# A change to a kernel

A Trainium2 kernel in Tile for eight cores. Each change is traced through the code before it is run; then its result is given, and at the end why.

## The inputs

From the reference program:

~~~python
D_MODEL = 1024
BATCH = 1
SEQ = 256
DEPTH = 2
HG_HEADS = 4
HG_DK = 128
HG_DV = 128
HG_WIDTH = HG_HEADS * HG_DV
HG_CHUNK = 64
DA_HEADS = 4
DA_HEAD_DIM = 64
DA_V_DIM = 2 * DA_HEAD_DIM
DA_WIDTH = DA_HEADS * DA_V_DIM
Q_BLOCK = 128
D_FF = 2816
N_EXPERTS = 8
TOP_K = 2
D_FF_EXPERT = 3584
N_DENSE = (DEPTH + 1) // 2
N_MOE = DEPTH // 2
ADA_CHUNKS = 6
EPS = 1e-6
IN_SIZES = (HG_HEADS * HG_DK, HG_HEADS * HG_DK, HG_WIDTH, HG_WIDTH,
            DA_HEADS * 2 * DA_HEAD_DIM, DA_HEADS * 2 * DA_HEAD_DIM, DA_WIDTH,
            D_MODEL, D_MODEL)
D_IN = sum(IN_SIZES)
kernel_name = "hybrid_hgrn2_diffattn_moe_adaln"
_drawn_inputs = setup_float32
def setup_float32(seed: int = 0) -> dict:
    key = jax.random.key(0)
    ks = jax.random.split(key, 24)
    f32 = jnp.float32
    D = D_MODEL
    def nrm(k, shape, scale):
        return jax.random.normal(k, shape, f32) * scale
    def gain(k, shape):
        return 1.0 + 0.05 * jax.random.normal(k, shape, f32)
    return {
        "x": nrm(ks[0], (BATCH, SEQ, D), 1.0),
        "c": nrm(ks[1], (BATCH, D), 1.0),
        "ada_w": nrm(ks[2], (DEPTH, D, ADA_CHUNKS * D), 0.5 * D ** -0.5),
        "ada_b": nrm(ks[3], (DEPTH, ADA_CHUNKS * D), 0.02),
        "norm_mix_g": gain(ks[4], (DEPTH, D)),
        "norm_ffn_g": gain(ks[5], (DEPTH, D)),
        "w_in": nrm(ks[6], (DEPTH, D, D_IN), D ** -0.5),
        "hgrn_lb_logits": nrm(ks[7], (DEPTH, HG_HEADS * HG_DK), 0.5),
        "hgrn_norm_g": gain(ks[8], (DEPTH, HG_DV)),
        "da_qnorm_g": gain(ks[9], (DEPTH, DA_HEAD_DIM)),
        "da_knorm_g": gain(ks[10], (DEPTH, DA_HEAD_DIM)),
        "da_lambda": nrm(ks[11], (DEPTH, 4, DA_HEAD_DIM), 0.1),
        "da_subln_g": gain(ks[12], (DEPTH, DA_V_DIM)),
        "w_branch_a": nrm(ks[13], (DEPTH, HG_WIDTH, D), HG_WIDTH ** -0.5),
        "w_branch_b": nrm(ks[14], (DEPTH, DA_WIDTH, D), DA_WIDTH ** -0.5),
        "w_out": nrm(ks[15], (DEPTH, D, D), D ** -0.5),
        "ffn_w1": nrm(ks[16], (N_DENSE, D, D_FF), D ** -0.5),
        "ffn_w3": nrm(ks[17], (N_DENSE, D, D_FF), D ** -0.5),
        "ffn_w2": nrm(ks[18], (N_DENSE, D_FF, D), D_FF ** -0.5),
        "moe_router": nrm(ks[19], (N_MOE, D, N_EXPERTS), D ** -0.5),
        "moe_w1": nrm(ks[20], (N_MOE, N_EXPERTS, D, D_FF_EXPERT), D ** -0.5),
        "moe_w3": nrm(ks[21], (N_MOE, N_EXPERTS, D, D_FF_EXPERT), D ** -0.5),
        "moe_w2": nrm(ks[22], (N_MOE, N_EXPERTS, D_FF_EXPERT, D), D_FF_EXPERT ** -0.5),
    }
def setup_float32(seed=0):
    import zlib
    import numpy as np
    out = dict(_drawn_inputs(seed))
    spreads = {}
    factors = {'hgrn_norm_g': 4.492,
     'da_qnorm_g': 5.262,
     'da_knorm_g': 4.406,
     'da_lambda': 2.669,
     'da_subln_g': 4.607}
    for name, (base, spread) in spreads.items():
        noise = np.random.default_rng([zlib.crc32(name.encode()), seed]).standard_normal(out[name].shape)
        drawn = base * np.exp(spread * noise) if base else spread * noise
        out[name] = __import__('jax').numpy.asarray(drawn.astype(out[name].dtype))
    for name, factor in factors.items():
        out[name] = (out[name] * factor).astype(out[name].dtype)
    return out
def setup_inputs():
    return {k: jnp.asarray(v).astype(jnp.bfloat16) for k, v in setup_float32(0).items()}
~~~

## The kernel

This version passes the check below. Parts that the changes do not touch are left out, as marked.

~~~python
import math
import numpy as np
import ml_dtypes
import concourse.bass as bass
from concourse import mybir
G8 = [list(range(8))]
BF = mybir.dt.bfloat16
FH = mybir.dt.float16
F32 = mybir.dt.float32
I32 = mybir.dt.int32
A = mybir.ActivationFunctionType
O = mybir.AluOpType
X = mybir.AxisListType.X
CORES = ("core_a", "core_b", "hbm")
EPS = 1e-6
NEG = -1e30
LV = [256, 128, 64, 32, 16, 8, 4, 2]
RING = 15
SET_LN = "natural_log_exp_and_others"
SET_SILU = "silu_and_others"
def input_shard_spec():
    return {
# ... lines 23 to 61 left out
def kernel(tc, ins, outs):
    nc = tc.nc
    V, S, P, T = nc.vector, nc.scalar, nc.gpsimd, nc.tensor
# ... lines 65 to 69 left out
    with tc.sbuf_pool(name="cst", bufs=1) as cst, \
# ... lines 71 to 74 left out
        def psum(dt=F32):
            return pp.tile([128, 512 if dt == F32 else 1024], dt, name="psb", tag="psb")
        warm_tile = ppw.tile([128, 512], F32, name="warm")
        keep = tc.keep_in_program_order
        def warm(n, marker=None, prev=None):
            for i in range(n):
                m = keep(T.matmul(warm_tile[:], cB[:, 0:128], cB[:, 0:512], start=True, stop=True))
                if i == 0 and prev is not None:
                    order_only(m, prev)
                if i == 0 and marker is not None:
                    after(m, marker)
        def after(inst, marker):
            if marker is not None:
                tc.add_manual_dep(inst.ins, marker.ins.name, mybir.DependencyInfo(mybir.DependencyClass.Sync, mybir.DependencyReason.DATA),
                                  reason="weight stream pacing")
        acts, pend = [], []
        def order_only(inst, prev):
            tc.add_manual_dep(inst.ins, prev.ins.name, mybir.DependencyInfo(mybir.DependencyClass.NoSync, mybir.DependencyReason.SCHED_ONLY),
                              reason="activation table order")
        def act(*a, **kw):
            inst = S.activation(*a, **kw)
            for p in pend:
                order_only(inst, p)
            acts.append(inst)
            if len(acts) > 3:
                pend.clear()
            return inst
        def table(name):
            inst = S.preload_act_table_set(name)
            for p in acts[-10:]:
                order_only(inst, p)
            acts.clear()
            pend[:] = [inst]
# ... lines 108 to 110 left out
        def done(*keys):
            consumed.update(keys)
        def ring(key):
            if key not in ring_tiles:
                order.append(key)
                ring_tiles[key] = rg.tile([128, 4096], BF, name="ring", tag="ring")
            return ring_tiles[key]
        def kp(ap):
            return ap.rearrange("(k p) c -> p k c", p=128)
        def view(key, n, c, off=0):
            return ring(key)[:, off:off + n * c].rearrange("p (k c) -> p k c", c=c)
        pieces = []
        def piece(key, off, n, c, src, parts=128):
            pieces.append((key, off, n, c, src, parts))
        def add_ada(l):
            src = kp(ins["ada_w"][l])
            for h in range(2):
                piece(f"ada{l}{h}", 0, 4, 768, src[:, 4 * h:4 * h + 4])
        def add_win(l):
            src = kp(ins["w_in"][l])
            base = (pid % 4) * 128 + (pid // 4) * 2048
            for j in (1, 0, 2, 3):
                piece(f"wA{l}", 1024 * j, 8, 128, src[:, :, bass.ds(base + 512 * j, 128)])
            for j in range(2):
                piece(f"wB{l}", 1024 * j, 8, 128, src[:, :, bass.ds(pid * 128 + 3584 + 1024 * j, 128)])
        def add_out(l):
            piece(f"wB{l}", 2048, 4, 128, kp(ins["w_branch_a"][l]))
            piece(f"wB{l}", 2560, 4, 128, kp(ins["w_branch_b"][l]))
            piece(f"wB{l}", 3072, 8, 128, ins["w_out"][l].rearrange("(p k) c -> p k c", k=8))
        def add_gu(c):
            for nm, w in (("g", "moe_w1"), ("u", "moe_w3")):
                for h in range(4):
                    piece(f"{nm}{c}", 1024 * h, 2, 512, kp(ins[w][0, 0])[:, 2 * h:2 * h + 2, 512 * c:512 * c + 512])
# ... lines 144 to 160 left out
        def stream(us, marker=None):
            while ptr[0] < len(pieces):
                key, off, k, c, src, parts = pieces[ptr[0]]
                us -= k * max(c * 2, 512) * parts / 360e3
                if us < 0 or key not in ring_tiles and len(order) >= RING and order[len(order) - RING] not in consumed:
                    return
                ptr[0] += 1
                dst = view(key, k, c, off)
                if parts < 128:
                    dst = dst[0:parts]
                after(nc.sync.dma_start(out=dst, in_=src), marker)
        table(SET_LN)
        crow = cst.tile([8, 128], BF, name="crow")
        rows = cst.tile([128, 128], BF, name="rows")
        V.memset(rows[:], 0.0)
        cB = cst.tile([128, 708], BF, name="cB")
        cP = cst.tile([128, 392], BF, name="cP")
# ... lines 178 to 180 left out
        R_AB, R_NM, R_NF, R_HG, R_SL, R_LB, R_QN, R_KN, R_LV = 8, 20, 36, 52, 54, 56, 58, 60, 62
# ... lines 182 to 186 left out
        xt = xe.tile([128, 2, 1024], BF, name="xt")
        nc.sync.dma_start(out=xt[:], in_=ins["x"][0].rearrange("(t p) d -> p t d", p=128))
        xo = xe.tile([128, 2, 128], BF, name="xo")
        nc.scalar.dma_start(out=cP[:], in_=tb_p[bass.ds(pid, 1)].rearrange("o p c -> (o p) c"))
        rows2 = cst.tile([128, 128], BF, name="rows2")
# ... lines 192 to 195 left out
        for R_, nm in ((R_QN, "da_qnorm_g"), (R_KN, "da_knorm_g")):
            nc.gpsimd.dma_start(out=rows2[R_:R_ + 2, :].rearrange("l (h d) -> l h d", h=2),
                                in_=ins[nm][:, :].unsqueeze(1).broadcast_to([2, 2, 64]))
        nc.gpsimd.dma_start(out=rows2[62:70, 0:64], in_=ins["da_lambda"].rearrange("l a d -> (l a) d"))
        rt = cst.tile([128, 8], BF, name="rt")
# ... lines 201 to 208 left out
        onest = cst.tile([128, 128], BF, name="onest")
        P.memset(onest[:], 1.0)
        ones = onest[:]
        onesf = cst.tile([128, 256], F32, name="onesf")
        P.memset(onesf[:], 1.0)
        epst = cst.tile([128, 1], F32, name="epst")
        V.memset(epst[:], EPS)
        idh = cst.tile([128, 128], FH, name="idh")
        V.tensor_copy(idh[:], ident)
        cF = cst.tile([128, 128], F32, name="cF")
        P.tensor_copy(cF[:], ident)
        vec = cst.tile([128, 128], F32, name="vec")
        ps = psum(dt=BF)
        T.transpose(ps[:, 0:8], crow[:], ident[0:8, 0:8])
        tmp = cst.tile([128, 4, 8], F32, name="cst_tmp")
        V.tensor_copy(tmp[:, 3], ps[:, 0:8])
        act(tmp[:, 0], tmp[:, 3], A.Exp, scale=-1.0)
        V.tensor_scalar(tmp[:, 1], tmp[:, 0], 1e18, 1.0, O.min, O.add)
        V.reciprocal(tmp[:, 2], tmp[:, 1])
        cs = cst.tile([128, 8], FH, name="cs")
        V.tensor_tensor(cs[:], tmp[:, 3], tmp[:, 2], O.mult)
        ps = psum(dt=BF)
        T.transpose(ps[:, 0:128], rows[:], ident)
        V.tensor_copy(vec[:, 8:52], ps[:, 8:52])
        onehot = cst.tile([128, 8], F32, name="onehot")
        agt = {}
        for n, sh, dt in (("ada0", [128, 8, 6], F32), ("ada1", [128, 8, 6], F32), ("o", [128, 8, 256], FH), ("y", [128, 8, 256], FH),
                          ("x", [128, 8, 154], F32), ("f", [128, 8, 256], BF)):
            agt[n] = wk.tile(sh, dt, name="ag_" + n)
        agv = {n: agt[n][:] for n in ("ada0", "ada1", "o", "y", "f")}
        agv["x"] = agt["x"][:, :, 0:130]
        agv["r"] = agt["x"][:]
        for t in range(2):
            agv[f"m{t}"] = agt["f"][:].rearrange("p r f -> p (r f)")[:, 1024 * t:1024 * t + 1024].rearrange("p (r c) -> p r c", r=8)
            agv[f"z{t}"] = agt["o"][:].bitcast(BF).rearrange("p r f -> p (r f)")[:, 1024 * t:1024 * t + 1024]
        nsem = 15
        with tc.collective(replica_groups=G8, shared_outs=[t[:] for t in agt.values()], sems=nsem) as cc:
            sem_i = [0]
            pace = [None]
            def gather(name, src, repeat="R p f -> S p R f", rearrange=None, sizes=None):
                sem = cc.sems[sem_i[0]]
                sem_i[0] += 1
                dst = agv[name]
                if rearrange:
                    inc = cc.remote_dma_broadcast_einops(dst, src, remote_sem=sem, rearrange=rearrange)
                else:
                    inc = cc.remote_dma_broadcast_einops(dst, src, remote_sem=sem, repeat=repeat, sizes=sizes)
                cc.wait_inc(sem, inc, acquire=[dst])
                return dst
            def ada_layer(l, hook=None):
                ps = psum()
                for h in range(2):
                    for j in range(6):
                        for k in range(4):
                            keep(T.matmul(ps[:, 6 * h + j:6 * h + j + 1], view(f"ada{l}{h}", 4, 768)[:, k, 128 * j:128 * j + 128],
                                          cs[:, 4 * h + k:4 * h + k + 1], start=k == 0, stop=k == 3))
                done(f"ada{l}0", f"ada{l}1")
                mine = wk.tile([128, 6], F32, name="ada_m", tag=f"ada_m{l}")
                adb = wk.tile([128, 6], F32, name="ada_b", tag=f"ada_b{l}")
                V.tensor_tensor(adb[:], ps[:, 0:6], vec[:, R_AB + 6 * l:R_AB + 6 * l + 6], O.add)
                pace[0] = V.tensor_tensor(mine[:], ps[:, 6:12], adb[:], O.add)
                full = gather(f"ada{l}", mine[:])
                hook and hook(cc.last_trigger)
                fv = full.rearrange("p r j -> p (r j)").rearrange("p (c k) -> p c k", k=8)
                res = cst.tile([128, 2, 8], F32, name=f"adaA{l}")
                V.scalar_tensor_tensor(res[:, 0], fv[:, 1], 1.0, vec[:, R_NM + 8 * l:R_NM + 8 * l + 8], O.add, O.mult)
                V.scalar_tensor_tensor(res[:, 1], fv[:, 4], 1.0, vec[:, R_NF + 8 * l:R_NF + 8 * l + 8], O.add, O.mult)
                shb = cst.tile([128, 2, 8], FH, name=f"shb{l}")
                V.tensor_copy(shb[:], fv[:, 0:4:3])
                own_t = cst.tile([128, 5, 8], F32, name=f"ownt{l}")
                oh = onehot[:].unsqueeze(1).broadcast_to([128, 2, 8])
                own_ops = [V.tensor_tensor(own_t[:, 0:2], res[:], oh, O.mult),
                           V.tensor_tensor(own_t[:, 2:4], fv[:, 2:6:3], oh, O.mult),
                           V.tensor_tensor(own_t[:, 4], fv[:, 3], onehot[:], O.mult)]
                own = cst.tile([128, 5], F32, name=f"own{l}")
                V.tensor_reduce(own[:], own_t[:], X, O.add)
                return dict(fv=fv, a=res, shb=shb, own=own, own_ops=own_ops)
            def start_rest(trig):
                trig = pace[0]
                order_only(V.tensor_copy(onehot[:], cP[:, 0:8]), trig)
                stream(11.8, trig)
                after(nc.sync.dma_start(out=xo[:], in_=ins["x"][0].rearrange("(t p) d -> p t d", p=128)[:, :, bass.ds(pid * 128, 128)]), trig)
                stream(10, trig)
            AD0 = ada_layer(0, start_rest)
            AD = {0: AD0}
            ps = psum(dt=BF)
            keep(T.transpose(ps[:, 0:128], rows2[:], ident))
            vec2 = V.tensor_copy(vec[:, 52:128], ps[:, 52:128])
            xsq = xe.tile([128, 2, 1024], BF, name="xsq")
            st = xe.tile([128, 4], F32, name="st")
            act(xsq[:, 0], xt[:, 0], A.Square, accum_out=st[:, 0:1])
            m = V.scalar_tensor_tensor(xsq[:, 1], xt[:, 1], 1.0, xt[:, 1], O.mult, O.mult, accum_out=st[:, 1:2])
            order_only(m, pace[0])
            order_only(vec2, m)
            act(st[:, 2:4], st[:, 0:2], A.Ln, scale=1.0 / 1024, bias=epst[:])
            act(st[:, 2:4], st[:, 2:4], A.Exp, scale=-0.5)
            xn = xe.tile([128, 2, 1024], FH, name="xn")
            for t in range(2):
                V.tensor_scalar(xn[:, t], xt[:, t], st[:, 2 + t:3 + t], None, O.mult)
            hT = xe.tile([128, 8, 256], FH, name="hT")
            warm(5)
            pts = [psum(dt=FH) for _ in range(3)]
            def hcol(k):
                b = 2 if k == 4 else k // 4
                o0 = 0 if k == 4 else 256 * (k % 4)
                return pts[b][:, o0:o0 + 256]
            for k in (0, 1, 5, 2, 6, 3, 7, 4):
                for t in range(2):
                    keep(T.transpose(hcol(k)[:, 128 * t:128 * t + 128], xn[:, t, 128 * k:128 * k + 128], idh[:]))
            warm(2)
            for k in (0, 5, 1, 6, 2, 7, 3, 4):
                pv = hcol(k)
                if k >= 5:
                    act(hT[:, k], pv, A.Identity, scale=AD0["a"][:, 0, k:k + 1], bias=AD0["fv"][:, 0, k:k + 1])
                else:
                    last = V.tensor_scalar(hT[:, k], pv, AD0["a"][:, 0, k:k + 1], AD0["fv"][:, 0, k:k + 1], O.mult, O.add)
            for m in AD0["own_ops"]:
                order_only(m, last)
            lamp = cst.tile([128, 4], F32, name="lamp")
            lams = cst.tile([128, 4], F32, name="lams")
            nlam = cst.tile([128, 2], F32, name="nlam")
            gq = cst.tile([128, 2], F32, name="gq")
            gsl = cst.tile([128, 2], F32, name="gsl")
            lb = cst.tile([128, 4], F32, name="lb")
            lnp = cst.tile([128, 1], F32, name="lnp")
            lam_init = [0.8 - 0.6 * math.exp(-0.3 * l) for l in range(2)]
            def small_vectors():
                lvv = vec[:, R_LV:R_LV + 8].rearrange("p (l b) -> p l b", b=2)
                V.tensor_tensor(lamp[:], lvv[:, :, 0], lvv[:, :, 1], O.mult)
                lampb = cst.tile([128, 2, 4], BF, name="lampb")
                V.tensor_copy(lampb[:, 0], lamp[:])
                V.tensor_tensor(lampb[:, 1], lamp[:], lampb[:, 0], O.subtract)
                ps = psum()
                for i in range(2):
                    T.matmul(ps[:, 0:4], ones, lampb[:, i], start=i == 0, stop=i == 1)
                act(lams[:], ps[:, 0:4], A.Exp)
                V.tensor_scalar(gq[:], vec[:, R_QN:R_QN + 2], 0.125, None, O.mult)
                for l in range(2):
                    V.tensor_tensor(nlam[:, l:l + 1], lams[:, 2 * l + 1:2 * l + 2], lams[:, 2 * l:2 * l + 1], O.subtract)
                    V.tensor_scalar(nlam[:, l:l + 1], nlam[:, l:l + 1], -lam_init[l], None, O.add)
                    V.tensor_scalar(gsl[:, l:l + 1], vec[:, R_SL + l:R_SL + l + 1], 1.0 - lam_init[l], None, O.mult)
                V.tensor_tensor(lb[:, 0:1], vec[:, R_LB:R_LB + 1], vec[:, R_LB + 1:R_LB + 2], O.subtract)
                act(lb[:, 1:2], lb[:, 0:1], A.Exp)
                V.tensor_scalar(lb[:, 1:2], lb[:, 1:2], 1.0, None, O.add)
                V.reciprocal(lb[:, 2:3], lb[:, 1:2])
                V.tensor_scalar(lb[:, 3:4], lb[:, 2:3], -1.0, 1.0, O.mult, O.add)
                V.tensor_scalar(lb[:, 2:3], lb[:, 2:3], 1e-30, None, O.add)
                act(lnp[:], lb[:, 3:4], A.Ln)
            xr = wk.tile([128, 256], F32, name="xr")
            def rstd_from(dst, src, n):
                act(dst, src, A.Ln, scale=1.0 / n, bias=epst[:])
                return act(dst, dst, A.Exp, scale=-0.5)
            def bcast_rstd(full, tag):
                tot = wk.tile([128, 2], F32, name="tot", tag="tot" + tag)
                V.tensor_reduce(tot[:], full[:, :, 128:130].rearrange("p r t -> p t r"), X, O.add)
                rstd_from(tot[:], tot[:], 1024)
                rep = wk.tile([128, 2, 128], FH, name="rep", tag="rep")
                V.tensor_copy(rep[:], tot[:].unsqueeze(2).broadcast_to([128, 2, 128]))
                def finish():
                    ps = psum()
                    for t in range(2):
                        keep(T.matmul(ps[:, 128 * t:128 * t + 128], rep[:, t], idh[:], start=True, stop=True))
                    R = wk.tile([128, 256], F32, name="R", tag="R")
                    if tag == "f":
                        V.tensor_copy(R[:], ps[:, 0:256])
                    else:
                        act(R[:], ps[:, 0:256], A.Copy)
                    return R
                return finish
            def send_x(a_own):
                pay = wk.tile([128, 130], F32, name="pay", tag="pay")
                V.tensor_scalar(pay[:].bitcast(FH)[:, 0:256], xr[:], a_own, None, O.mult)
                sq = wk.tile([128, 256], BF, name="sqx", tag="sqx")
                act(sq[:], xr[:], A.Square)
                ps = psum()
                for t in range(2):
                    T.matmul(ps[:, t:t + 1], sq[:, 128 * t:128 * t + 128], ones[:, 0:1], start=True, stop=True)
                warm(4)
                pace[0] = V.tensor_copy(pay[:, 128:130], ps[:, 0:2])
                return gather("x", pay[:])
            def sigmoid(dst, x, prev):
                order_only(act(dst, x, A.Exp, scale=-1.0), prev)
                V.tensor_scalar(dst, dst, 1e18, 1.0, O.min, O.add)
                act(dst, dst, A.Ln)
                act(dst, dst, A.Exp, scale=-1.0)
            def proj_bias(l, sh):
                psb = psum()
                for j in range(6):
                    w_ = view(f"wA{l}", 8, 128, 1024 * j) if j < 4 else view(f"wB{l}", 8, 128, 1024 * (j - 4))
                    for k in range(8):
                        keep(T.matmul(psb[:, j:j + 1], w_[:, k], sh[:, k:k + 1], start=k == 0, stop=k == 7))
                bias = wk.tile([128, 6], F32, name="pbias")
                V.tensor_copy(bias[:], psb[:, 0:6])
                nbias = wk.tile([128, 6], F32, name="pnbias")
                V.tensor_scalar(nbias[:], bias[:], -1.0, None, O.mult)
                return bias, nbias
            def mixer(l, hsrc, R, bias_sh):
                z = wk.tile([128, 256], F32, name="z", tag="z")
                qkv = wk.tile([128, 3, 256], FH, name="qkv", tag="qkv")
                bias = None
                def wcol(j):
                    return view(f"wA{l}", 8, 128, 1024 * j) if j < 4 else view(f"wB{l}", 8, 128, 1024 * (j - 4))
# ... lines 411 to 414 left out
                def block_g():
                    gate_mm.append(psum())
                    block_mm(3, gate_mm[0])
                def block_mm(j, ps, off=0, mid=None):
                    for i, k in enumerate((0, 1, 5, 2, 6, 3, 7, 4)):
                        if mid is not None and i == 6:
                            mid()
                        keep(T.matmul(ps[:, off:off + 256], wcol(j)[:, k], hsrc[:, k, 0:256], start=i == 0, stop=i == 7))
# ... lines 423 to 425 left out
                R = Rbox[0] if Rbox else None
# ... lines 427 to 436 left out
                for p_ in pa + [ps4]:
                    T.matmul(p_[:, 0:1], ident, ones[:, 0:1], start=True, stop=True)
                def evac(wk, a, prev=None):
                    ps, j = ((pq, 0), (pv, 2))[a]
                    if R is None:
                        m = V.tensor_copy(qkv[:, 1 + a], ps[:, 0:256])
                    else:
                        t = wk.tile([128, 256], F32, name="evqv", tag=f"evqv{a}")
# ... lines 445 to 449 left out
                    if prev is not None:
                        order_only(m, prev)
                def branch_mm(j):
                    block_mm(j, ps4, 256 * (j - 4))
                def gate(wk, prev):
                    gs = wk.tile([128, 256], F32, name="gs_h")
                    pg = gate_mm[0]
                    if R is None:
                        keep(act(gs[:], pg[:, 0:256], A.Exp, scale=-1.0))
                    else:
                        gt = wk.tile([128, 256], F32, name="gt_h")
                        order_only(V.tensor_tensor(gt[:], pg[:, 0:256], R[:], O.mult), prev)
                        keep(act(gs[:], gt[:], A.Exp, scale=-1.0, bias=nbias[:, 3:4]))
                    V.tensor_scalar(gs[:], gs[:], 1e18, 1.0, O.min, O.add)
                    yield
                    keep(act(gs[:], gs[:], A.Ln))
                    prev = yield
                    keep(act(gs[:], gs[:], A.Exp, scale=-1.0))
                    if R is None:
                        m = V.tensor_tensor(gs[:], gs[:], pg[:, 0:256], O.mult)
                    else:
                        m = V.scalar_tensor_tensor(gs[:], gt[:], bias[:, 3:4], gs[:], O.add, O.mult)
                    order_only(m, prev)
                    yield gs
                op = wk.tile([128, 256], FH, name="op", tag="op")
# ... lines 475 to 481 left out
                oall = gather("o", op[:])
                warm(4 if l == 0 else 5)
                sg = wk.tile([128, 2, 256], F32, name="sg", tag="sg")
                if R is None:
                    m = act(sg[:].rearrange("p a t -> p (a t)"), ps4[:], A.Exp, scale=-1.0)
                    yield m
                else:
                    m = V.tensor_tensor(sg[:], ps4[:].rearrange("p (a t) -> p a t", a=2), R[:].unsqueeze(1).broadcast_to([128, 2, 256]), O.mult)
                    yield m
                    for i in range(2):
                        act(sg[:, i], sg[:, i], A.Exp, scale=-1.0, bias=nbias[:, 4 + i:5 + i])
                V.tensor_scalar(sg[:], sg[:], 1e18, 1.0, O.min, O.add)
                act(sg[:], sg[:], A.Ln)
                act(sg[:], sg[:], A.Exp, scale=-1.0)
                wpa = view(f"wB{l}", 8, 128, 2048)
                wo = view(f"wB{l}", 8, 128, 3072)
# ... lines 498 to 502 left out
                for k in range(4, 8):
                    keep(T.matmul(psB[:, 0:256], wpa[:, k], oall[:, k], start=k == 4, stop=k == 7))
                warm(0 if l == 0 else 8)
                ya = wk.tile([128, 2, 256], F32, name="ya", tag="ya")
                V.tensor_tensor(ya[:, 0], psA[:, 0:256], sg[:, 0], O.mult)
                V.tensor_tensor(ya[:, 1], psB[:, 0:256], sg[:, 1], O.mult)
                yb = wk.tile([128, 256], FH, name="yb", tag="yb")
# ... lines 510 to 516 left out
                done(f"wB{l}")
                warm(2)
                V.scalar_tensor_tensor(xr[:], ps[:, 0:256], AD[l]["own"][:, 2:3], xr[:], O.mult, O.add)
                yield None
            def head_norm(wk, o, n, lhsT, gain, dst, ps, tag, prev=None):
                sq = wk.tile([128, 256], BF, name="hsq", tag="hsq" + tag)
                act(sq[:], o, A.Square)
                m = T.matmul(ps[:, 0:256], lhsT, sq[:], start=True, stop=True)
                if prev is not None:
                    order_only(m, prev)
                rs = wk.tile([128, 256], F32, name="hrs", tag="hrs" + tag)
                rstd_from(rs[:], ps[:, 0:256], n)
                V.scalar_tensor_tensor(dst, o, gain, rs[:], O.mult, O.mult)
                return ps
            def hg_body(l, zt, qkv, evac, gate, block_g, branch_mm, op, pa, wk):
# ... lines 532 to 535 left out
                a = wk.tile([128, 4, 256], F32, name="hga")
# ... lines 537 to 542 left out
                kd = wk.tile([128, 256], F32, name="hgkd")
                f = wk.tile([128, 256], F32, name="hgf")
                b2 = wk.tile([128, 2, 256], F32, name="hgb")
# ... lines 546 to 564 left out
                D = wk.tile([128, 7, 256], F32, name="hgD")
                F = wk.tile([128, 7, 256], FH, name="hgF")
                Wl = wk.tile([128, 8, 256], FH, name="hgW")
                def halves(tile, h, mid):
                    n = 128 // h
                    ps_ = tile.shape[1] * 256
                    if mid:
                        return bass.AP(tile[:].tensor, h - 1, [[ps_, 128], [2 * h, n], [256, 2], [0, h]])
                    return bass.AP(tile[:].tensor, 0, [[ps_, 128], [2 * h, n], [256 + h, 2], [1, h]])
                def lv(t, i, h):
                    return t[:, i].rearrange("p (n a b) -> p n a b", a=2, b=h)
                hs = [B // 2 for B in LV]
                for i in range(5, 7):
                    P.tensor_tensor(lv(D, i, hs[i]), halves(b2, hs[i], False), halves(b2, hs[i], True), O.subtract)
                P.tensor_tensor(Wl[:, 7], f[:], qkv[:, 1], O.mult)
                STt = wk.tile([128, 384], FH, name="hgST")
                P.memset(STt[:], 0.0)
                for grp in ((0,), (1, 2), (3, 4), (5, 6)):
                    for i in grp:
                        if i < 5:
                            V.tensor_tensor(lv(D, i, hs[i]), halves(b2, hs[i], False), halves(b2, hs[i], True), O.subtract)
                    keep(act(F[:, grp[0]:grp[-1] + 1], D[:, grp[0]:grp[-1] + 1], A.Exp))
                    for i in grp:
                        lastW = V.tensor_tensor(lv(Wl, i, hs[i]), lv(F, i, hs[i]), halves(qkv, hs[i], False), O.mult)
                vt = wk.tile([128, 2, 128], FH, name="vt_h")
# ... lines 590 to 609 left out
                for i in (5, 4, 2, 3, 0, 1):
                    for j in range(8):
# ... lines 612 to 619 left out
                        T.matmul(Gv[pr, i, j // 4], lh, rh, start=True, stop=True, tile_position=(0, 32 * (j % 4)))
                warm(4)
                Gm = wk.tile([128, 6, 2, 32], F32, name="hgG")
                V.tensor_tensor(Gm[:], Gv, maskt.unsqueeze(2).broadcast_to([128, 6, 2, 32]), O.mult)
                Gr = wk.tile([128, 2, 32], FH, name="hgGr")
                with nc.allow_low_precision(reason="the masks are disjoint: one term of each sum is not zero"):
                    V.tensor_reduce(Gr[:], Gm[:].rearrange("p l t c -> p t c l"), X, O.add)
                Sd = wk.tile([128, 2, 128], FH, name="hgSd")
                mSd = V.tensor_tensor(Sd[:].rearrange("p t (j c) -> p t j c", c=32), Gr[:].unsqueeze(2).broadcast_to([128, 2, 4, 32]),
                                cB[:, 704:708].unsqueeze(1).unsqueeze(3).broadcast_to([128, 2, 4, 32]), O.mult)
                next(gg)
                gs = gg.send(mSd)
# ... lines 632 to 636 left out
                sq = wk.tile([128, 256], BF, name="hsqh")
                keep(act(sq[:], pso[:, 0:256], A.Square))
                og = wk.tile([128, 256], F32, name="og_h")
                V.scalar_tensor_tensor(og[:], pso[:, 0:256], vec[:, R_HG + l:R_HG + l + 1], gs[:], O.mult, O.mult)
                ps = psS
                T.matmul(ps[:, 0:256], ones, sq[:], start=True, stop=True)
                rs = wk.tile([128, 256], F32, name="hrsh")
                rstd_from(rs[:], ps[:, 0:256], 128)
                warm(4)
                V.tensor_tensor(op[:], og[:], rs[:], O.mult)
            def da_body(l, zt, qkv, evac, branch_mm, op, pa, wk):
                qn = wk.tile([128, 256], FH, name="qn")
                kn = wk.tile([128, 256], FH, name="kn")
                psk = head_norm(wk, zt[:], 64, bones, vec[:, R_KN + l:R_KN + l + 1], kn[:], pa[0], "k")
                evac(wk, 0)
                psq = head_norm(wk, qkv[:, 1], 64, bones, gq[:, l:l + 1], qn[:], pa[1], "q")
# ... lines 653 to 658 left out
                vt = wk.tile([128, 2, 128], FH, name="vt_d")
                m = V.tensor_copy(vt[:], psv[:, 0:256].rearrange("p (t c) -> p t c", t=2))
                mx = wk.tile([128, 4], F32, name="mx")
                lsum = wk.tile([128, 4], F32, name="lsum")
                pe = wk.tile([128, 2, 384], F32, name="pexp")
                for c in range(2):
# ... lines 665 to 669 left out
                    for i in range(2):
                        cr = slice(128 * i, 128 + 256 * i)
                        V.tensor_reduce(mx[:, 2 * c + i:2 * c + i + 1], ps[:, cr], X, O.max, negate=True)
                        m = act(pe[:, c, cr], ps[:, cr], A.Exp, bias=mx[:, 2 * c + i:2 * c + i + 1],
                                     accum_out=lsum[:, 2 * c + i:2 * c + i + 1])
                branch_mm(5)
                warm(3)
                rl = wk.tile([128, 4], F32, name="rl")
                V.reciprocal(rl[:], lsum[:])
                V.tensor_scalar(rl[:, 2:4], rl[:, 2:4], nlam[:, l:l + 1], None, O.mult)
                w = wk.tile([128, 384], FH, name="wda")
                for i in range(2):
# ... lines 682 to 687 left out
                wT = wk.tile([128, 384], FH, name="wT")
# ... lines 689 to 692 left out
                sq = wk.tile([128, 256], BF, name="hsqo")
                act(sq[:], pso[:, 0:256], A.Square)
                ps = psq
                T.matmul(ps[:, 0:256], ones, sq[:], start=True, stop=True)
                og = wk.tile([128, 256], F32, name="og_d")
                V.tensor_scalar(og[:], pso[:, 0:256], gsl[:, l:l + 1], None, O.mult)
                rs = wk.tile([128, 256], F32, name="hrso")
                rstd_from(rs[:], ps[:, 0:256], 128)
                warm(2)
                V.tensor_tensor(op[:], og[:], rs[:], O.mult)
            mx0 = mixer(0, hT, None, None)
            stream(3.0, next(mx0))
            cw = [128, 128, 96]
            def fw(i):
                return view(("f1", "f3")[i], 8, 352)
            ps = psum(dt=BF)
            for t in range(2):
                keep(T.transpose(ps[:, 128 * t:128 * t + 128], xo[:, t], ident))
            xr_ps = ps
            warm(5)
            ytrig = next(mx0)
            stream(4.6, ytrig)
            AD[1] = AD1 = ada_layer(1)
            order_only(V.tensor_copy(xr[:], xr_ps[:, 0:256]), pace[0])
            psb = psum()
            for i in range(2):
                for j in range(3):
                    for k in range(8):
                        keep(T.matmul(psb[0:cw[j], 3 * i + j:3 * i + j + 1], fw(i)[:, k, 128 * j:128 * j + cw[j]], AD0["shb"][:, 1, k:k + 1],
                                      start=k == 0, stop=k == 7))
            warm(6)
            next(mx0)
            xes.__exit__(None, None, None)
            xa32 = send_x(AD0["own"][:, 1:2])
            stream(11.7, pace[0])
            xa = agt["x"][:].bitcast(FH)
            fb = wk.tile([128, 6], F32, name="fb")
            for j in range(3):
                after(V.tensor_copy(fb[0:cw[j], j:6:3], psb[0:cw[j], j:6:3]), pace[0])
            warm(2)
            Rf = bcast_rstd(xa32, "f")
            with tc.sbuf_pool(name="ffp", bufs=1, reuse_waits="tile") as wf:
                table(SET_SILU)
                hid = wf.tile([128, 3, 256], BF, name="hid")
                mk = None
                for j in range(3):
                    c = cw[j]
                    tt = wf.tile([128, 2, 256], F32, name="ftt", tag=f"ftt{j}")
                    for i in range(2):
                        ps = psum()
                        for k in range(8):
                            keep(T.matmul(ps[0:c, 0:256], fw(i)[:, k, 128 * j:128 * j + c], xa[:, k, 0:256], start=k == 0, stop=k == 7))
                        if i + j == 0:
                            Rf = Rf()
                        V.tensor_tensor(tt[0:c, i], ps[0:c, 0:256], Rf[0:c], O.mult)
                    act(tt[0:c, 0], tt[0:c, 0], A.Silu, bias=fb[0:c, j:j + 1])
                    V.scalar_tensor_tensor(hid[0:c, j], tt[0:c, 1], fb[0:c, 3 + j:4 + j], tt[0:c, 0], O.add, O.mult)
                table(SET_LN)
                done("f1", "f3")
                fo = wf.tile([128, 8, 256], BF, name="fo")
                f2 = view("f2", 3, 1024)
                for d in range(8):
                    ps = psum()
                    for j in range(3):
                        c = cw[j]
                        T.matmul(ps[:, 0:256], f2[0:c, j, 128 * d:128 * d + 128], hid[0:c, j], start=j == 0, stop=j == 2)
                    if d % 2:
# ... lines 760 to 764 left out
                stream(3.0, fo_last)
                pb1 = proj_bias(1, AD1["shb"][:, 0])
                warm(4)
            ps = psum()
            for r in range(8):
                keep(T.matmul(ps[:, 0:256], ident, fr[:, r], start=r == 0, stop=r == 7))
            V.scalar_tensor_tensor(xr[:], ps[:, 0:256], AD0["own"][:, 3:4], xr[:], O.mult, O.add)
            xa32 = send_x(AD1["own"][:, 0:1])
            stream(14.6, pace[0])
            mx1 = mixer(1, xa, lambda: bcast_rstd(xa32, "m"), pb1)
            stream(3.0, next(mx1))
            stream(3.0, next(mx1))
            next(mx1)
            pay = wk.tile([128, 154], F32, name="payr")
            xa2 = wk.tile([128, 256], FH, name="xa2")
            V.tensor_scalar(xa2[:], xr[:], AD1["own"][:, 1:2], None, O.mult)
            sq = wk.tile([128, 256], BF, name="sqx", tag="sqx")
            act(sq[:], xr[:], A.Square)
            shr = wk.tile([128, 128], FH, name="shr")
            V.tensor_copy(shr[:], AD1["own"][:, 4:5].broadcast_to([128, 128]))
# ... lines 785 to 789 left out
            for t in range(2):
                T.matmul(psl[:, 9 * t:9 * t + 8], xa2[:, 128 * t:128 * t + 128], rt[:], start=True, stop=True)
                T.matmul(psl[:, 9 * t + 8:9 * t + 9], sq[:, 128 * t:128 * t + 128], ones[:, 0:1], start=True, stop=True)
            warm(6)
            act(pay[:].bitcast(FH)[:, 0:256], pst[:, 0:256], A.Copy)
            m = V.tensor_copy(pay[:, 128:154], psl[:, 0:26])
            rf = gather("r", pay[:])
            stream(200, m)
            rx = rf.bitcast(FH)
            with tc.sbuf_pool(name="moe", bufs=1, reuse_waits="tile") as wm:
# ... lines 800 to 802 left out
                red = wm.tile([128, 27], F32, name="red")
                mred = V.tensor_reduce(red[:, 0:26], rf[:, :, 128:154].rearrange("p r c -> p c r"), X, O.add)
                rv = red[:, 0:18].rearrange("p (t c) -> p t c", c=9)
                rstd = wm.tile([128, 2], F32, name="mrstd")
                rstd_from(rstd[:], rv[:, :, 8], 1024)
                ow3 = wm.tile([128, 3, 8], F32, name="ow3")
                V.tensor_tensor(ow3[:], red[:].rearrange("p (a c) -> p a c", c=9)[:, :, 0:8], onehot[:].unsqueeze(1).broadcast_to([128, 3, 8]), O.mult)
                own3 = wm.tile([128, 3], F32, name="own3")
                V.tensor_reduce(own3[:], ow3[:], X, O.add)
                warm(3, mred)
                lg = wm.tile([128, 2, 8], F32, name="lg")
                for t in range(2):
                    V.scalar_tensor_tensor(lg[:, t], rv[:, t, 0:8], rstd[:, t:t + 1], red[:, 18:26], O.mult, O.add)
                m8 = wm.tile([128, 2, 8], F32, name="m8")
                for t in range(2):
                    V.max(m8[:, t], lg[:, t])
                rr = wm.tile([128, 2, 4], F32, name="rr")
                for t in range(2):
                    V.scalar_tensor_tensor(rr[:, t, 0:1], own3[:, t:t + 1], rstd[:, t:t + 1], own3[:, 2:3], O.mult, O.add)
                msk = wm.tile([128, 2], BF, name="msk")
# ... lines 823 to 825 left out
                T.matmul(psp[:, 1:2], triu, msk[:, 1:2], start=True, stop=False)
                T.matmul(psp[:, 1:2], ones, msk[:, 0:1], start=False, stop=True)
                T.matmul(psp[:, 2:3], ones, msk[:, 0:1], start=True, stop=False)
                T.matmul(psp[:, 2:3], ones, msk[:, 1:2], start=False, stop=True)
                warm(2)
                pm = wm.tile([128, 4], F32, name="pm")
                V.scalar_tensor_tensor(pm[:, 0:2], psp[:, 0:2], 1.0, msk[:], O.add, O.mult)
                V.tensor_scalar(pm[:, 2:4], pm[:, 0:2], -128.0, None, O.add)
                cnt = wm.tile([128, 2], I32, name="cnt")
                V.tensor_scalar(cnt[:, 1:2], psp[:, 2:3], 16.0, 128.0, O.max, O.min)
                V.tensor_copy(cnt[:, 0:1], psp[:, 2:3])
                Psel = wm.tile([128, 2, 128], FH, name="Psel")
                for t in range(2):
                    V.tensor_scalar(Psel[:, t], iota1, pm[:, t:t + 1], rstd[:, t:t + 1], O.is_equal, O.mult)
                V.tensor_tensor(rr[:, :, 0], rr[:, :, 0], m8[:, :, 0], O.subtract)
                V.tensor_tensor(rr[:, :, 2], m8[:, :, 1], m8[:, :, 0], O.subtract)
                act(rr[:, :, 0:3:2], rr[:, :, 0:3:2], A.Exp)
                V.tensor_scalar(rr[:, :, 2], rr[:, :, 2], 1.0, None, O.add)
                V.reciprocal(rr[:, :, 2], rr[:, :, 2])
                V.tensor_tensor(rr[:, :, 3], rr[:, :, 0], rr[:, :, 2], O.mult)
                table(SET_SILU)
                yov = wm.tile([128, 2, 1024], BF, name="yov")
                after(P.memset(yov[:], 0.0), mred)
                mzero = wm.tile([128, 512], BF, name="mzero")
                P.memset(mzero[:], 0.0)
                hE = wm.tile([128, 8, 128], BF, name="hE")
                def select(dst, P_, banks=None):
                    for h in range(2):
                        ps = banks[h] if banks else psum()
                        for k in range(4):
                            for t in range(2):
                                T.matmul(ps[:, 128 * k:128 * k + 128], rx[:, 4 * h + k, 128 * t:128 * t + 128], P_[:, t], start=t == 0, stop=t == 1)
                        V.tensor_tensor(dst[:, 4 * h:4 * h + 4], ps[:].rearrange("p (k c) -> p k c", k=4),
                                        AD1["fv"][:, 3, 4 * h:4 * h + 4].unsqueeze(2).broadcast_to([128, 4, 128]), O.add)
                select(hE, Psel)
                ncol = nc.tensor.value_load(cnt[0:1, 1:2], min_val=16, max_val=128)
                cols = nc.tensor.shape_register(0)
                setn = keep(nc.tensor.move_shape([cols], [[(1, ncol)]]))
                def ptrans(off, bank=None):
                    Pc = wm.tile([128, 2, 128], BF, name="Pc", tag="Pc")
                    for t in range(2):
                        V.tensor_scalar(Pc[:, t], iota1, pm[:, off + t:off + t + 1], rr[:, t, 3:4], O.is_equal, O.mult)
                    psc = bank[:].bitcast(BF) if bank else psum(dt=BF)
                    for t in range(2):
                        T.transpose(psc[:, 128 * t:128 * t + 128], Pc[:, t], ident)
                    PT = wm.tile([128, 256], BF, name="PT", tag=f"PT{off}")
                    V.tensor_copy(PT[:], psc[:, 0:256])
                    return PT
                PT = ptrans(0)
                hm = wm.tile([128, 28, 128], BF, name="hm")
                for c in range(7):
                    wgu = (view(f"g{c}", 8, 512), view(f"u{c}", 8, 512))
                    for h in range(2):
# ... lines 879 to 886 left out
                        sl = wm.tile([128, 256], F32, name="msl", tag=f"msl{h}")
# ... lines 888 to 904 left out
                yT = wm.tile([128, 8, 128], BF, name="yT")
                g2c = AD1["fv"][:, 5]
                psy = psum(dt=BF)
                ysl = wm.tile([128, 1024], BF, name="ysl")
                ym = wm.tile([128, 2, 1024], BF, name="ym")
# ... lines 910 to 940 left out
                zb = wm.tile([128, 2, 128], BF, name="zb")
# ... lines 942 to 952 left out
def overflow(tc, nc, ins, wm, banks, pm, rstd, rr, iota1, select, ptrans, yov, g2c, cF):
    V, S, T = nc.vector, nc.scalar, nc.tensor
    with tc.sbuf_pool(name="ovf", bufs=1, reuse_waits="tile") as wo:
        P2 = wo.tile([128, 2, 128], FH, name="P2")
        for t in range(2):
            V.tensor_scalar(P2[:, t], iota1, pm[:, 2 + t:3 + t], rstd[:, t:t + 1], O.is_equal, O.mult)
        h2 = wo.tile([128, 8, 128], FH, name="h2")
# ... lines 960 to 962 left out
        zero = wo.tile([128, 512], BF, name="ozero")
# ... lines 964 to 966 left out
        with tc.For_i(0, 3584, 128) as f:
            wx = wo.tile([128, 2, 8, 128], BF, name="owx")
            for i, nm in enumerate(("moe_w1", "moe_w3")):
                nc.sync.dma_start(out=wx[:, i], in_=ins[nm][0, 0].rearrange("(k p) c -> p k c", p=128)[:, :, bass.ds(f, 128)])
            wd = wo.tile([128, 1024], BF, name="owd")
# ... lines 972 to 975 left out
            sl = wo.tile([128, 128], F32, name="osl")
            S.activation(sl[:], ps[:, 0:128], A.Silu)
            hx = wo.tile([128, 128], BF, name="ohx")
# ... lines 979 to 983 left out
        ys = wo.tile([128, 1024], BF, name="oys")
        g2r = wo.tile([128, 8, 128], F32, name="og2r")
        V.tensor_copy(g2r[:], g2c.unsqueeze(2).broadcast_to([128, 8, 128]))
        for n in range(2):
# ... lines 988 to 990 left out
            g2s = wo.tile([128, 512], F32, name="og2s", tag=f"og2s{n}")
# ... lines 992 to 998 left out
~~~

## The check

Each version is built for the chip and then run in the instruction-level simulator with its race detector on. The run must end, and the outputs must be finite and agree with the reference within bounds. A version can fail by a data race, a semaphore race, a deadlock, NaN or inf, wrong values, a read of memory that it has not written, or a refusal by the build. The simulator fills memory that was never written with NaN and refuses most reads of bytes that still belong to an earlier tile. Tile gives a tile its slot at its first write; tiles of one tag take their slots in the order in which the code first writes them, while other ready work may be reordered; a deadlock over slots is found when the kernel is built.

## Change 1, to the kernel above

~~~diff
--- before.py
+++ after.py
@@ -300,13 +300,30 @@
             m = V.scalar_tensor_tensor(xsq[:, 1], xt[:, 1], 1.0, xt[:, 1], O.mult, O.mult, accum_out=st[:, 1:2])
             order_only(m, pace[0])
             order_only(vec2, m)
+            lamp = cst.tile([128, 4], F32, name="lamp")
+            lams = cst.tile([128, 4], F32, name="lams")
+            nlam = cst.tile([128, 2], F32, name="nlam")
+            lvv = vec[:, R_LV:R_LV + 8].rearrange("p (l b) -> p l b", b=2)
+            V.tensor_tensor(lamp[:], lvv[:, :, 0], lvv[:, :, 1], O.mult)
+            lampb = cst.tile([128, 2, 4], BF, name="lampb")
+            V.tensor_copy(lampb[:, 0], lamp[:])
+            lam_last = V.tensor_tensor(lampb[:, 1], lamp[:], lampb[:, 0], O.subtract)
             act(st[:, 2:4], st[:, 0:2], A.Ln, scale=1.0 / 1024, bias=epst[:])
             act(st[:, 2:4], st[:, 2:4], A.Exp, scale=-0.5)
             xn = xe.tile([128, 2, 1024], FH, name="xn")
             for t in range(2):
-                V.tensor_scalar(xn[:, t], xt[:, t], st[:, 2 + t:3 + t], None, O.mult)
+                m = V.tensor_scalar(xn[:, t], xt[:, t], st[:, 2 + t:3 + t], None, O.mult)
+                order_only(m, lam_last)
             hT = xe.tile([128, 8, 256], FH, name="hT")
-            warm(5)
+            lam_init = [0.8 - 0.6 * math.exp(-0.3 * l) for l in range(2)]
+            warm(4)
+            ps = psum()
+            for i in range(2):
+                keep(T.matmul(ps[:, 0:4], ones, lampb[:, i], start=i == 0, stop=i == 1))
+            act(lams[:], ps[:, 0:4], A.Exp)
+            for l in range(2):
+                V.tensor_tensor(nlam[:, l:l + 1], lams[:, 2 * l + 1:2 * l + 2], lams[:, 2 * l:2 * l + 1], O.subtract)
+                V.tensor_scalar(nlam[:, l:l + 1], nlam[:, l:l + 1], -lam_init[l], None, O.add)
             pts = [psum(dt=FH) for _ in range(3)]
             def hcol(k):
                 b = 2 if k == 4 else k // 4
@@ -324,28 +341,13 @@
                     last = V.tensor_scalar(hT[:, k], pv, AD0["a"][:, 0, k:k + 1], AD0["fv"][:, 0, k:k + 1], O.mult, O.add)
             for m in AD0["own_ops"]:
                 order_only(m, last)
-            lamp = cst.tile([128, 4], F32, name="lamp")
-            lams = cst.tile([128, 4], F32, name="lams")
-            nlam = cst.tile([128, 2], F32, name="nlam")
             gq = cst.tile([128, 2], F32, name="gq")
             gsl = cst.tile([128, 2], F32, name="gsl")
             lb = cst.tile([128, 4], F32, name="lb")
             lnp = cst.tile([128, 1], F32, name="lnp")
-            lam_init = [0.8 - 0.6 * math.exp(-0.3 * l) for l in range(2)]
             def small_vectors():
-                lvv = vec[:, R_LV:R_LV + 8].rearrange("p (l b) -> p l b", b=2)
-                V.tensor_tensor(lamp[:], lvv[:, :, 0], lvv[:, :, 1], O.mult)
-                lampb = cst.tile([128, 2, 4], BF, name="lampb")
-                V.tensor_copy(lampb[:, 0], lamp[:])
-                V.tensor_tensor(lampb[:, 1], lamp[:], lampb[:, 0], O.subtract)
-                ps = psum()
-                for i in range(2):
-                    T.matmul(ps[:, 0:4], ones, lampb[:, i], start=i == 0, stop=i == 1)
-                act(lams[:], ps[:, 0:4], A.Exp)
                 V.tensor_scalar(gq[:], vec[:, R_QN:R_QN + 2], 0.125, None, O.mult)
                 for l in range(2):
-                    V.tensor_tensor(nlam[:, l:l + 1], lams[:, 2 * l + 1:2 * l + 2], lams[:, 2 * l:2 * l + 1], O.subtract)
-                    V.tensor_scalar(nlam[:, l:l + 1], nlam[:, l:l + 1], -lam_init[l], None, O.add)
                     V.tensor_scalar(gsl[:, l:l + 1], vec[:, R_SL + l:R_SL + l + 1], 1.0 - lam_init[l], None, O.mult)
                 V.tensor_tensor(lb[:, 0:1], vec[:, R_LB:R_LB + 1], vec[:, R_LB + 1:R_LB + 2], O.subtract)
                 act(lb[:, 1:2], lb[:, 0:1], A.Exp)
@@ -709,30 +711,23 @@
             for t in range(2):
                 keep(T.transpose(ps[:, 128 * t:128 * t + 128], xo[:, t], ident))
             xr_ps = ps
+            V.tensor_copy(agt["x"][:].bitcast(FH)[:, :, 260:261], AD0["shb"][:, 1].unsqueeze(2))
             warm(5)
             ytrig = next(mx0)
             stream(4.6, ytrig)
             AD[1] = AD1 = ada_layer(1)
             order_only(V.tensor_copy(xr[:], xr_ps[:, 0:256]), pace[0])
-            psb = psum()
-            for i in range(2):
-                for j in range(3):
-                    for k in range(8):
-                        keep(T.matmul(psb[0:cw[j], 3 * i + j:3 * i + j + 1], fw(i)[:, k, 128 * j:128 * j + cw[j]], AD0["shb"][:, 1, k:k + 1],
-                                      start=k == 0, stop=k == 7))
-            warm(6)
+            warm(4)
             next(mx0)
             xes.__exit__(None, None, None)
             xa32 = send_x(AD0["own"][:, 1:2])
             stream(11.7, pace[0])
             xa = agt["x"][:].bitcast(FH)
-            fb = wk.tile([128, 6], F32, name="fb")
-            for j in range(3):
-                after(V.tensor_copy(fb[0:cw[j], j:6:3], psb[0:cw[j], j:6:3]), pace[0])
             warm(2)
             Rf = bcast_rstd(xa32, "f")
             with tc.sbuf_pool(name="ffp", bufs=1, reuse_waits="tile") as wf:
                 table(SET_SILU)
+                fb = wf.tile([128, 6], F32, name="fb")
                 hid = wf.tile([128, 3, 256], BF, name="hid")
                 mk = None
                 for j in range(3):
@@ -741,7 +736,8 @@
                     for i in range(2):
                         ps = psum()
                         for k in range(8):
-                            keep(T.matmul(ps[0:c, 0:256], fw(i)[:, k, 128 * j:128 * j + c], xa[:, k, 0:256], start=k == 0, stop=k == 7))
+                            keep(T.matmul(ps[0:c, 0:261], fw(i)[:, k, 128 * j:128 * j + c], xa[:, k, 0:261], start=k == 0, stop=k == 7))
+                        V.tensor_copy(fb[0:c, 3 * i + j:3 * i + j + 1], ps[0:c, 260:261])
                         if i + j == 0:
                             Rf = Rf()
                         V.tensor_tensor(tt[0:c, i], ps[0:c, 0:256], Rf[0:c], O.mult)
~~~

### Trace

1. Hunks in order.
   - Hunk 1 moves `lamp`, `lams`, `nlam` and `lampb` (pool `cst`) ahead of the `st` activations. It orders `xn` after `lam_last`, cuts `warm(5)` to `warm(4)`, takes one `psb` bank for the lambda sums, and computes `nlam` before `pts`.
   - Hunk 2 removes the same work from `small_vectors`.
   - Hunk 3 writes FH column 260 of `agt["x"]` from `AD0["shb"][:, 1]`. It drops the `psb` bank with its 48 bias matmuls and the paced `fb` copies, and cuts `warm(6)` to `warm(4)`.
   - Hunk 4 allocates `fb` in `wf`. Hunk 5 widens the FFN matmuls to 261 columns and copies PSUM column 260 into `fb`.

2. Who writes the inputs of the moved lambda work? `lvv` is `vec[:, 62:70]`, written by `vec2 = V.tensor_copy(vec[:, 52:128], ps[:, 52:128])`, which is emitted just above. `lampb[:, 0]` and `lampb[:, 1]` both have writers before the matmuls. `ones` comes from `onest`, memset much earlier. The names `lams`, `nlam` and `lam_init` are bound before use, and `small_vectors` still uses `lam_init` from the enclosing scope. All reads have a writer under the same name.

3. Can the new order edges make a cycle? The Vector chain is `pace[0]` → `m` → `vec2` → `lamp` → `lampb` → `xn`. The kept TensorE chain is the `rows2` transpose, four warm matmuls, two lambda matmuls, then the transposes of `xn`. The lambda matmuls need `lampb` and `ones`, `lampb` needs `vec2`, and `vec2` needs the earlier transpose and, by its order edge, `m`. `act(lams[:], ...)` needs the matmuls and nothing later. No edge points back, so this is not a deadlock.

4. Are the lambda values unchanged? For i=0 the matmul has `start=True`, for i=1 `stop=True`; both write columns 0:4 of a fresh bank, and the pair sums the high and low parts as before. `nlam` for l=0 uses columns 1 and 0, for l=1 columns 3 and 2. `Exp` is in the active `SET_LN`. The one more `psb` tile before the three `pts` is freed after the `lams` read, with no dependence on `pts`. The bank count of `pp` is left out, but no hold-and-wait appears in the printed order.

5. Is the column-260 write in bounds and legal? `agt["x"]` is `[128, 8, 154]` F32, so 308 FH elements per rank. Column 260 is the low half of F32 column 130. The source `AD0["shb"][:, 1].unsqueeze(2)` is `[128, 8, 1]` FH, matching the destination. Both lie in SBUF and the start is 2-byte aligned. Legal.

6. Does a peer's remote write race with it? `agv["x"] = agt["x"][:, :, 0:130]` covers FH columns 0 to 259 of each rank's block. Column 260 is outside for every rank: for r=0 it is offset 260, for r=7 offset 2416, while r=7's payload ends at 2415. The gather `"r"` does cover F32 0:154, but only after the `f` exchange and the second layer; a peer's send there depends on data that this core sent after its FFN matmuls. The second `"x"` gather is behind the `f` exchange likewise: `fo` needs `hid`, which needs every widened matmul. Rules of the collective for a local write into a shared tile are not printed. On the printed lines the bytes are disjoint and ordered.

7. Are shapes and PSUM legal for the widened matmul? 261 fp32 columns are 1044 bytes, inside a 2 KiB bank; the Trainium skill's PSUM page limits one matmul output to one bank. The weight and moving dtypes are unchanged. For j=0, i=0 the bias goes to `fb[0:128, 0:1]`; for j=1, i=1 to column 4; for j=2, i=1 to `fb[0:96, 5:6]`. The reads `fb[0:c, j:j+1]` and `fb[0:c, 3+j:4+j]` follow both copies of that j. The bias is taken before the multiply by `Rf`, matching the old `psb` value. It closes.

8. What waits left with the removed block? The bank `psb` and the `after(..., pace[0])` edges on the `fb` copies go. The order edge on `xr` stays. `fw` tiles are still loaded by their own DMAs, tracked at the FFN matmuls, and `done("f1", "f3")` still comes after those. `fb` in `wf` is written after its pool opens. Nothing else leaned on the removed lines.

9. What do the columns between 256 and 259 hold? The matmul now reads `xa[:, k, 0:261]`, where formerly it stopped at 256. `pay[:, 128:130]` is F32, written by `pace[0] = V.tensor_copy(pay[:, 128:130], ps[:, 0:2])`. So FH columns 256 and 258 are the low halves of fp32 sums, and 257 and 259 the high halves. The bytes are written, so this is not an uninitialised read. But are they finite as fp16?

10. Work the bits. Each sum adds 128 squares of about unit size, say in [128, 256), where fp32 has ulp 2^-16. Its low 16 bits are the part of the sum below 1. Read as fp16, bits 10 to 14, worth 2^-6 to 2^-2, are the exponent. The bf16 squares have steps of 2^-7 and finer, so these bits are essentially arbitrary. All five are ones in about 1 of 32 cases, which is an fp16 inf or NaN. There are 128 partitions × 8 ranks × 2 sums = 2048 low halves, so about 64 such patterns. With this many, their absence is practically excluded. The high halves near 0x43xx read as about 3.5 and are harmless.

11. Where do they go? For k=0 to 7 the PE multiplies them by `fw` weights of both signs and sums over 128 partitions, so PSUM columns 256 and 258 become NaN in essentially every one of the six groups. The Vector reads are `ps[0:c, 0:256]` and `ps[0:c, 260:261]`; neither touches those columns. Matmul columns are independent, so `hid` and the final outputs stay finite. Later bank users begin with `start=True`, which overwrites their columns, or with a memset of the bank. The NaN exists only on the way, as an instruction's operand and result.

12. Does the old code ever feed these halves to a float instruction as fp16? `hsrc[:, k, 0:256]` in the mixer and `rx[..., 128 * t:128 * t + 128]` in `select` both stop at 256, and `bcast_rstd` reads 128:130 as F32. The change is the first consumer that misreads them. Whether the simulator objects to a nonfinite matmul operand or result that nobody reads is not settled by a printed line.

13. Weighing. Order, bounds, bank size and the bias arithmetic all close. The one concrete fault is certain in the data: the misread fp32 sums give nonfinite fp16 operands and NaN in unread PSUM columns of the first FFN matmuls. If the simulator judges only outputs and read values, the version would pass; if it watches values on the way, it stops there. The forecast is a NaN or inf on the way, with a pass as the serious alternative.

Verdict before the run: it produces NaN or inf (chance of passing: 40 in 100).

### Result

The version produced NaN or inf.

~~~text
concourse.bass_interp.WorkerFailure: Worker process crashed during simulation: 2 (exit code 1), 3 (exit code 1), 4 (exit code 1), 5 (exit code 1), 6 (exit code 1), 8 (exit code 1)
Worker 2 raised bass_rust.NonfiniteError: ag_x_179 has 5 nan elements, 0.01496647509578544%
(The other workers' errors are in this exception's `raised`, and on stderr.)
~~~

## Trying a fix

Step 10 found it. In Worker 2's line, 5 nan elements at 0.01496647509578544% make 33408 = 128 × 261: one `xa[:, k, 0:261]` operand of `ag_x_179`. The repair must make columns 256 to 259 finite after `bcast_rstd` reads the sums; the widened matmuls then stay.

~~~diff
--- before.py
+++ after.py
@@ -726,4 +726,5 @@
             warm(2)
             Rf = bcast_rstd(xa32, "f")
+            V.memset(agt["x"][:, :, 128:130], 0.0)
             with tc.sbuf_pool(name="ffp", bufs=1, reuse_waits="tile") as wf:
                 table(SET_SILU)
~~~

The memset covers exactly FH columns 256 to 259 of all eight blocks. It follows the acquired gather and the reduction of the sums, and every widened matmul waits for it. The next `x` pushes are ordered behind those matmuls through the `f` exchange. The delayed `finish` reads only `rep`. The remaining risks are a local write into a shared tile and a second fault, in bias accuracy or in left-out lines, that the NaN hid. Chance of passing: 86 in 100.

The patched version passed the check.

The pass confirms that finite values in columns 256 to 259 cure the fault; it was not run on a chip. The memset removes the NaN itself, but no value that the code reads from those PSUM banks depends on it: the repair serves the simulator's check. The forecast's order of the next `x` pushes rests on the `f` exchange, whose send and receive lines are left out; the pass shows no race there. The memset gives up an overlap: the first FFN matmuls now wait for it, and it waits for the reduction. "must make" is too strong: sums packed before the activations, outside the streamed range, would also do. The forecast's "reads only `rep`" is false: the matmul in `finish` also reads `idh[:]`.

## Why change 1 failed

The deciding rule comes from the message: the simulator refuses NaN in data that a matmul reads, whether or not anything reads the result columns. Before the change, the matmuls stopped at FH column 256, and only `bcast_rstd` read the sums, as F32.

On a chip only the checker objects: the bad values reach only PSUM columns 256 and 258, while the code reads `ps[0:c, 0:256]` and `ps[0:c, 260:261]`.

The trace in hindsight. The forecast was right. Step 9 decided it, with step 10's bit count.

Two details are false. Step 1 counts five hunks, but the diff has four: `fb` is allocated in hunk 3 and the matmuls are widened in hunk 4. The other is in step 10: "The bf16 squares have steps of 2^-7 and finer". A bf16 value in [4, 8) has a step of 2^-5, so squares of 2 and above are coarser; the smaller squares still fill the low bits.

The range "say in [128, 256)" was a guess about the data. Step 4 rested on the left-out bank count of `pp`, and step 6 on collective rules that are not printed; the patched version's pass shows no fault in either. The failing run settles the doubt of step 12: a NaN in a matmul operand is refused even when its output columns are never read.

To carry over. When a matmul's moving operand is widened to pick up an extra column of a packed, bitcast buffer, list what every column in between holds and in which dtype; raw fp32 halves read as fp16 can be NaN, which the simulator refuses even if those result columns are never read.
